# A change to a kernel

A Trainium2 kernel in raw Bass. Each change is traced through the code before it is run; then its result is given, and at the end why.

## The inputs

From the reference program:

~~~python
D_MODEL = 1024
BATCH = 1
SEQ = 256
DEPTH = 2
HEAD_DIM = 64
CHUNK = 64
Q_BLOCK = 128
N_HEADS_A = 8
N_HEADS_B = 8
N_HEADS_C = 8
N_HEADS_D = 8
N_KV_D = 2
LEFT_CHUNKS_C = 8
REL_CLIP = 128
WINDOW_D = 128
WINDOW_CHUNKS_D = WINDOW_D // CHUNK
D_FF = 2816
D_PLE = 256
EPS = 1e-6
NEG = -1e30
A_W = N_HEADS_A * HEAD_DIM
B_W = N_HEADS_B * HEAD_DIM
C_W = N_HEADS_C * HEAD_DIM
D_W = N_HEADS_D * HEAD_DIM
KV_W = N_KV_D * HEAD_DIM
MIX_EVEN = A_W + B_W
MIX_ODD = C_W + D_W
IN_EVEN = 3 * A_W + N_HEADS_A + 3 * B_W
IN_ODD = 3 * C_W + D_W + 2 * KV_W
kernel_name = 'hybrid_streaming_fox_sb_chunk_swa'
_drawn_inputs = setup_inputs
def setup_inputs(seed: int = 0) -> dict:
    key = jax.random.key(seed)
    ks = jax.random.split(key, 24)
    f32 = jnp.float32
    ne = (DEPTH + 1) // 2
    no = DEPTH // 2
    def w(k, shape, fan_in):
        return jax.random.normal(k, shape, f32) * fan_in ** -0.5
    def gain(k, shape):
        return 1.0 + 0.01 * jax.random.normal(k, shape, f32)
    return {
        'x': jax.random.normal(ks[0], (BATCH, SEQ, D_MODEL), f32),
        'p': jax.random.normal(ks[1], (DEPTH, BATCH, SEQ, D_PLE), f32),
        'ln_ffn1': gain(ks[2], (DEPTH, D_MODEL)),
        'w_ffn1_gu': w(ks[3], (DEPTH, D_MODEL, 2 * D_FF), D_MODEL),
        'w_ffn1_down': w(ks[4], (DEPTH, D_FF, D_MODEL), D_FF),
        'ln_mix': gain(ks[5], (DEPTH, D_MODEL)),
        'w_in_even': w(ks[6], (ne, D_MODEL, IN_EVEN), D_MODEL),
        'b_forget': 1.0 + 5.0 * jax.random.uniform(ks[7], (ne, N_HEADS_A), f32),
        'w_out_even': w(ks[8], (ne, MIX_EVEN, D_MODEL), MIX_EVEN),
        'w_in_odd': w(ks[9], (no, D_MODEL, IN_ODD), D_MODEL),
        'rel_bias': 0.1 * jax.random.normal(ks[10], (no, N_HEADS_C, 2 * REL_CLIP + 1), f32),
        'sinks': 0.5 * jax.random.normal(ks[11], (no, N_HEADS_D), f32),
        'w_out_odd': w(ks[12], (no, MIX_ODD, D_MODEL), MIX_ODD),
        'ln_ffn2': gain(ks[13], (DEPTH, D_MODEL)),
        'w_ffn2_gu': w(ks[14], (DEPTH, D_MODEL, 2 * D_FF), D_MODEL),
        'w_ffn2_down': w(ks[15], (DEPTH, D_FF, D_MODEL), D_FF),
        'ln_ple': gain(ks[16], (DEPTH, D_MODEL)),
        'w_ple_gate': w(ks[17], (DEPTH, D_MODEL, D_MODEL), D_MODEL),
        'w_ple_proj': w(ks[18], (DEPTH, D_PLE, D_MODEL), D_PLE),
        'ln_final': gain(ks[19], (D_MODEL,)),
    }
def setup_inputs(seed=0):
    import zlib
    import numpy as np
    out = dict(_drawn_inputs(seed))
    spreads = {}
    factors = {'ln_ffn1': 8.0,
     'ln_mix': 8.0,
     'rel_bias': 31.774,
     'sinks': 7.806,
     'ln_ffn2': 8.0,
     'ln_ple': 64.0,
     'ln_final': 32.215}
    for name, (base, spread) in spreads.items():
        noise = np.random.default_rng([zlib.crc32(name.encode()), seed]).standard_normal(out[name].shape)
        drawn = base * np.exp(spread * noise) if base else spread * noise
        out[name] = __import__('jax').numpy.asarray(drawn.astype(out[name].dtype))
    for name, factor in factors.items():
        out[name] = (out[name] * factor).astype(out[name].dtype)
    return out
~~~

## The kernel

This version passes the check below. Parts that the changes do not touch are left out, as marked.

~~~python
from contextlib import ExitStack
import concourse.bass as bass
from concourse import mybir
ALU = mybir.AluOpType
ACT = mybir.ActivationFunctionType
AX_X = mybir.AxisListType.X
F32 = mybir.dt.float32
F32R = mybir.dt.float32r
BF16 = mybir.dt.bfloat16
I32 = mybir.dt.int32
P = 128
D_MODEL, SEQ, D_FF, D_PLE, DEPTH = 1024, 256, 2816, 256, 2
HD = 64
HEADS = 8
GROUP_W = HEADS * HD
CHUNK = 64
REL_CLIP = 128
KD = D_MODEL // P
KF = D_FF // P
KPLE = D_PLE // P
TOK = SEQ // P
EPS = 1e-6
BIG = 1e30
RING = 4
CH = KD * 256
# ... lines 26 to 29 left out
SCALE = HD ** -0.5
class Phase:
    def __init__(self, kind, layer, which, c0, chunks, units):
        self.kind, self.layer, self.which, self.c0, self.chunks = kind, layer, which, c0, chunks
# ... lines 34 to 37 left out
        for kind, which, chunks, unit in (
            ("gu", 0, 2 * KF // 2, CH // 2), ("down", 0, 2 * KD, CH_DOWN // 2),
            ("in", 0, 12 if layer == 0 else 9, CH // 2), ("out", 0, 4, CH // 2),
            ("gu", 1, 2 * KF // 2, CH // 2), ("down", 1, 2 * KD, CH_DOWN // 2),
            ("proj", 0, 1, CH // 2), ("gate", 0, 4, CH // 2),
        ):
# ... lines 44 to 51 left out
        scale = -SCALE if neg else SCALE
# ... lines 53 to 75 left out
X_BANK = 2
# ... lines 77 to 80 left out
    for ph in phases:
# ... lines 82 to 103 left out
def trunk(nc, x, p, ln_ffn1, w_ffn1_gu, w_ffn1_down, ln_mix, w_in_even, b_forget, w_out_even, w_in_odd,
# ... lines 105 to 108 left out
    for ph in phases:
# ... lines 110 to 116 left out
    with ExitStack() as ctx:
        def sb(name, shape, dt):
            return ctx.enter_context(nc.sbuf_tensor(name, shape, dt))
        def sem(name):
            return ctx.enter_context(nc.semaphore(name))
        xT = sb("xT", [P, KD, SEQ], F32)
        xsA = sb("xsA", [P, KD, 2, SEQ], F32R)
        raw = sb("raw", [P, RING, CH], F32)
        wsp = sb("wsp", [P, RING, 2, CH], F32R)
        with ExitStack() as region:
            osp = region.enter_context(nc.sbuf_tensor("osp", [P, KD, 2, SEQ], F32R))
            qT = region.enter_context(nc.sbuf_tensor("qT", [P, 8, SEQ], F32))
            kT = region.enter_context(nc.sbuf_tensor("kT", [P, 8, SEQ], F32))
# ... lines 130 to 132 left out
        with ExitStack() as region:
            xin = region.enter_context(nc.sbuf_tensor("xin", [P, TOK, D_MODEL], F32))
            gin = region.enter_context(nc.sbuf_tensor("gin", [P, P], F32))
            proj = region.enter_context(nc.sbuf_tensor("proj", [P, KD, SEQ], F32))
            yT = region.enter_context(nc.sbuf_tensor("yT", [P, KD, SEQ], F32))
            yN = region.enter_context(nc.sbuf_tensor("yN", [P, TOK, D_MODEL], F32))
            rel_sb = region.enter_context(nc.sbuf_tensor("rel_sb", [HEADS, 3 * P], F32))
# ... lines 140 to 142 left out
        with ExitStack() as region:
            pin = region.enter_context(nc.sbuf_tensor("pin", [P, TOK, D_PLE], F32))
            gain_rows = region.enter_context(nc.sbuf_tensor("gain_rows", [P, D_MODEL], F32))
            region.enter_context(nc.sbuf_tensor("pin_pad", [P, 6 * 2 * SEQ - TOK * D_PLE - D_MODEL], F32))
            psp = region.enter_context(nc.sbuf_tensor("psp", [P, KPLE, 2, SEQ], F32R))
# ... lines 148 to 155 left out
        ident = sb("ident", [P, P], F32)
        cumtri = sb("cumtri", [P, 2 * P], F32)
        negtri = sb("negtri", [P, P], F32)
        negones = sb("negones", [P, P], F32)
        gains = sb("gains", [P, (4 * DEPTH + 1) * KD], F32)
# ... lines 161 to 167 left out
        ssum = sb("ssum", [P, 2], F32)
        rstd = sb("rstd", [P, SEQ], F32)
        rdiag = sb("rdiag", [P, TOK, P], F32)
# ... lines 171 to 175 left out
        rfin = sb("rfin", [P, TOK], F32)
        wf_raw = sb("wf_raw", [P, KD, HEADS], F32)
        wf = sb("wf", [P, 2, KD, HEADS], F32R)
        bf = sb("bf", [P, HEADS], F32)
        nsink = sb("nsink", [P, HEADS], F32)
        fl = sb("fl", [P, TOK, HEADS], F32)
        fa = sb("fa", [P, TOK, HEADS], F32)
        logf = sb("logf", [P, TOK, HEADS], F32)
        fcum = sb("fcum", [P, TOK, HEADS], F32)
        negmax = sb("negmax", [P, 2, 2], F32)
        rowsum = sb("rowsum", [P, 4, 2], F32)
        rinv = sb("rinv", [P, 4, 2], F32)
        ps = ctx.enter_context(nc.psum_tensor("ps", [P, 8, 512], F32))
        BANK_S, BANK_PT, BANK_F = 4, 6, 7
        BANK_O = (3, 7)
        BANK_COL, BANK_ROW = 7, 6
        landed = [sem(f"landed{s}") for s in range(RING)]
        hi = sem("hi")
# ... lines 194 to 201 stand in the diff
        gains_t, gains_ready = sem("gains_t"), sem("gains_ready")
        gu_cross, gu_sum, gu_norm = sem("gu_cross"), sem("gu_sum"), sem("gu_norm")
        gu_silu, gu_prod, gu_hi, gu_lo = sem("gu_silu"), sem("gu_prod"), sem("gu_hi"), sem("gu_lo")
        resid, xs_hi, xs_lo = sem("resid"), sem("xs_hi"), sem("xs_lo")
        sq_ready, sq_added = sem("sq_ready"), sem("sq_added")
        col_done, row_done = sem("col_done"), sem("row_done")
        nstep, rcol_ready, rdiag_ready, rstd_ready = sem("nstep"), sem("rcol_ready"), sem("rdiag_ready"), sem("rstd_ready")
        qk_ready, v_ready = sem("qk_ready"), sem("v_ready")
        f_biased = sem("f_biased")
        wf_hi, wf_lo, fl_done, f_step, f_act = sem("wf_hi"), sem("wf_lo"), sem("fl_done"), sem("f_step"), sem("f_act")
        half_resid, tile_half = sem("half_resid"), sem("tile_half")
        fcum_done, fk_done, bias_ready = sem("fcum_done"), sem("fk_done"), sem("bias_ready")
        chunk_bias, chunk_mask = sem("chunk_bias"), sem("chunk_mask")
        sink_set = sem("sink_set")
        k_swapped = sem("k_swapped")
        scores_done, logits_ready = sem("scores_done"), sem("logits_ready")
        exp_done, pt_done, pt_ready = sem("exp_done"), sem("pt_done"), sem("pt_ready")
        sb_abs, sb_e, sb_log, sb_sp, incl_done, sb_a = sem("sb_abs"), sem("sb_e"), sem("sb_log"), sem("sb_sp"), sem("incl_done"), sem("sb_a")
        norm_step, probs_ready, pv_done = sem("norm_step"), sem("probs_ready"), sem("pv_done")
        os_hi, os_lo = sem("os_hi"), sem("os_lo")
        p_t, p_hi, p_lo = sem("p_t"), sem("p_hi"), sem("p_lo")
        proj_ready, g_norm, g_sig, g_prod = sem("proj_ready"), sem("g_norm"), sem("g_sig"), sem("g_prod")
        in_gain, x_natural, row_gate, row_prod, row_sum = sem("in_gain"), sem("x_natural"), sem("row_gate"), sem("row_prod"), sem("row_sum")
        row_squared, row_scaled, rfin_ready = sem("row_squared"), sem("row_scaled"), sem("rfin_ready")
        y_low, y_high, stored = sem("y_low"), sem("y_high"), sem("stored")
# ... lines 227 to 233 stand in the diff
            col = (norm % 4) * DEPTH * KD + (norm // 4) * KD + m if norm < 4 * DEPTH else 4 * DEPTH * KD + m
            return gains[:, col:col + 1]
        def stream(norm):
            return xsB if norm == 4 else xsA
        heads = [(layer, group, h) for layer in range(DEPTH) for group in range(2) for h in range(HEADS)]
        is_sb = [layer == 0 and group == 1 for layer, group, h in heads]
        soft_no = [sum(not s for s in is_sb[:g]) for g in range(len(heads))]
        stick_no = [sum(is_sb[:g]) for g in range(len(heads))]
        def head_q(g):
            _, group, h = heads[g]
            r = HD * (h % 2)
            return slice(r, r + HD), 4 * group + h // 2
# ... lines 246 to 250 left out
        def keys_of(t):
            return slice(0, P) if t == 0 else slice(P, LOGITS)
        def prob_cols(t, sink=0):
            first, n = ((0, P), (P + 1, 2 * P))[t]
# ... lines 255 to 285 left out
        def weight_source(ph, r):
            i = ph.layer
            if ph.kind == "gu":
                w = (w_ffn1_gu, w_ffn2_gu)[ph.which]
                pair, up = r
                return w[i].rearrange("(k p) n -> p k n", p=P)[:, :, bass.ds(pair * 256 + up * D_FF, 256)]
            if ph.kind == "down":
                w = (w_ffn1_down, w_ffn2_down)[ph.which]
                m, half = r
                return w[i].rearrange("(k p) n -> p k n", p=P)[:, half * (KF // 2):(half + 1) * (KF // 2), bass.ds(m * P, P)]
            if ph.kind == "in":
                w = (w_in_even, w_in_odd)[i]
                if i == 1 and r >= 6:
                    r = (8, 6, 7)[r - 6]
                col = r * 256 + (HEADS if i == 0 and r >= 6 else 0)
                return w[0].rearrange("(k p) n -> p k n", p=P)[:, :, col:col + 256]
            if ph.kind == "out":
                w = (w_out_even, w_out_odd)[i]
                return w[0].rearrange("(k p) n -> p k n", p=P)[:, :, r * 256:(r + 1) * 256]
            if ph.kind == "gate":
                return w_ple_gate[i].rearrange("(k p) n -> p k n", p=P)[:, :, r * 256:(r + 1) * 256]
            return w_ple_proj[i].rearrange("(k p) n -> p k n", p=P)
        block = ctx.enter_context(nc.Block())
        @block.sync
        def _(sp):
            def load(ph, r, c, lap=0):
                if not (isinstance(lap, int) and c < RING):
                    sp.wait_ge(lo, 2 * (c - RING) + 2 + 2 * RING * lap)
# ... lines 314 to 333 stand in the diff
                    for r in range(ph.chunks - 2, ph.chunks):
                        load(ph, (r // 2, r % 2), c0 + r)
                elif ph.kind == "down":
                    with sp.Fori(0, ph.chunks // RING) as i:
                        for r in range(RING):
                            load(ph, (2 * i + r // 2, r % 2), c0 + r, lap=i)
                else:
                    for r in range(ph.chunks):
                        load(ph, r, c0 + r)
            out_rows = out[0].rearrange("(t p) d -> p t d", p=P)
            for t in range(TOK):
                sp.wait_ge(y_high, t + 1)
                sp.dma_start(out_rows[:, t, D_MODEL // 2:], yN[:, t, D_MODEL // 2:]).then_inc(stored, 16)
            sp.wait_ge(stored, 2 * 16 * TOK)
        @block.gpsimd
        def _(pool):
            made = [0]
            def const(ins):
                made[0] += 1
                ins.then_inc(consts, 1)
            def settle():
                pool.wait_ge(consts, made[0])
# ... lines 356 to 414 left out
        def _(act):
            ptr = [0]
            def split_unit(u, ph, lap=0):
                c, half = u // 2, u % 2
# ... lines 419 to 421 left out
                if half == 0 and not (u == 0 and isinstance(lap, int)) or u == 1 and isinstance(lap, int):
                    act.wait_ge(landed[s], 16 * (c // RING + 1) + 16 * lap)
                if half == 0:
                    if c >= RING:
                        act.wait_ge(tile_done, tile_end[c - RING] + 2 * RING * lap)
                act.activation(wsp[:, s, 0, half * n:(half + 1) * n], raw[:, s, half * n:(half + 1) * n],
                               ACT.Copy).then_inc(hi, 1)
            def phase_of(u):
                return [ph for ph in phases if ph.c0 <= u // 2][-1]
            def advance(to):
                while ptr[0] < min(to, 2 * n_chunks):
                    split_unit(ptr[0], phase_of(ptr[0]))
                    ptr[0] += 1
            state = {"T": 0}
            def hidden_step(F, T, b, f, units):
                act.wait_ge(tile_done, T)
                act.activation(cross[:], ps[:, b:b + 3:2, SEQ:], ACT.Copy).then_inc(gu_cross, 1)
# ... lines 439 to 443 left out
                act.activation(hff[:, f, 0, :], hidden[:], ACT.Copy).then_inc(gu_hi, 1)
            def gate_up(ph):
                F0, c0, T0 = ph.F0, ph.c0, state["T"]
# ... lines 447 to 457 left out
                with act.Fori(0, laps) as i:
                    for j in range(RING):
                        f = 2 + j
                        units = tuple((lambda q=ptr[0] + 2 * j + h: split_unit(q, ph, lap=i)) for h in range(2))
                        hidden_step(F0 + f + RING * i, T0 + 4 * (f // 2) + f % 2 + 3 + 2 * RING * i, gu_bank(f),
                                    RING * i + f, units)
                ptr[0] += 2 * RING * laps
# ... lines 465 to 467 left out
            def next_tile():
                state["T"] += 1
                act.wait_ge(tile_done, state["T"])
            def new_stream(norm, m):
                R = KD * norm + m
                act.wait_ge(resid, R + 1)
                act.activation(stream(norm)[:, m, 0, :], xT[:, m], ACT.Copy, scale=gain(norm, m)).then_inc(xs_hi, 1)
                if R >= KD + 2:
                    act.wait_ge(sq_added, R - KD - 1)
                act.activation(sq[:, R % 2], xT[:, m], ACT.Square).then_inc(sq_ready, 1)
            nc.scalar.preload_act_table_set("silu_and_others")
            for n, g in enumerate((ln_ffn1, ln_mix, ln_ffn2, ln_ple)):
# ... lines 480 to 512 stand in the diff
                    new_stream(norm, m)
                    if m < KD - 1:
                        advance(2 * (ph.c0 + 2 * m + 6))
            def mixer_in(ph, norm):
                if ph.layer == 1:
                    act.wait_ge(tile_done, state["T"])
                    src = bass.AP(rel_scratch, 0, [[1, P], [3 * P, HEADS], [1, 257]])
                    act.dma_start(hankel[:], src).then_inc(rel_back, 16)
                for n, (chunk, col, what, idx, scale) in enumerate(IN_TILES[ph.layer]):
                    next_tile()
                    if is_v(what):
                        if what == "v":
                            group, j, t = idx
                            start, w = GROUP_W * group + 256 * j, 256
                        else:
                            t, start, w = idx, GROUP_W, P
                        act.wait_ge(rcol_ready, norm + 1)
                        act.activation(vN[:, t, start:start + w], ps[:, in_bank(n), 0:w], ACT.Copy,
                                       scale=rcol[:, t:t + 1]).then_inc(v_ready, 1)
# ... lines 532 to 537 left out
                    if ph.layer == 1 and n == 3:
                        act.wait_ge(rel_back, 16)
                        for col, far in ((0, P), (P, 2 * P), (2 * P, P)):
                            act.activation(bias[:, :, col:col + P], hankel[:, :, far:far - P:-1], ACT.Copy,
                                           scale=-1.0).then_inc(chunk_bias, 1)
                    if ph.layer == 0 and n == 0:
                        nc.scalar.preload_act_table_set("natural_log_exp_and_others")
                        act.wait_ge(f_step, 2)
                        act.activation(fa[:], fa[:], ACT.Exp, scale=-1.0).then_inc(f_act, 1)
# ... lines 547 to 551 left out
            def weights_of(g):
# ... lines 553 to 555 left out
                for t in range(TOK):
                    act.wait_ge(logits_ready, 2 * b + t + 1)
                    row = probs[:, s, prob_cols(t, swa)]
                    act.activation(row, row, ACT.Exp, bias=negmax[:, s, t:t + 1], scale=-1.0,
                                   accum_out=rowsum[:, g % 4, t:t + 1]).then_inc(exp_done, 1)
            def attention_step(layer, i):
                first, n = 2 * HEADS * layer, 2 * HEADS
                g = first + i
                if 3 <= i and i % 2 == 1:
                    pair = (g - 3) // 2
                    act.wait_ge(pv_done, 2 * pair + 2)
                    act.activation(osp[:, pair % KD, 0, :], ps[:, BANK_O[pair % 2], 0:SEQ], ACT.Copy).then_inc(os_hi, 1)
# ... lines 568 to 672 left out
        def _(dve):
# ... lines 674 to 682 left out
            def advance(to):
                while ptr[0] < min(to, 2 * n_chunks):
                    split_unit(ptr[0], phase_of(ptr[0]))
                    ptr[0] += 1
# ... lines 687 to 702 left out
            def gate_up(ph):
                F0, T0 = ph.F0, state["T"]
# ... lines 705 to 723 left out
            def next_tile():
                state["T"] += 1
                dve.wait_ge(tile_done, state["T"])
            def low_part(norm, m):
                R = KD * norm + m
                dve.wait_ge(xs_hi, R + 1)
                xs = stream(norm)
                dve.wait_ge(resid, R + 1)
                dve.scalar_tensor_tensor(xs[:, m, 1, :], xT[:, m], gain(norm, m), xs[:, m, 0, :].bitcast(F32),
                                         ALU.mult, ALU.subtract).then_inc(xs_lo, 1)
            def inverse_root(norm):
# ... lines 735 to 740 left out
                else:
                    dve.wait_ge(sq_nat, TOK)
                sums = ps[:, BANK_COL, 0:TOK] if norm else ssum[:]
                step(dve.tensor_scalar(var[:], sums, 1.0 / D_MODEL, EPS, ALU.mult, ALU.add))
                dve.tensor_scalar(nhalf[:], var[:], -0.5, None, ALU.mult).then_inc(nstep, 1)
                state["n"] += 1
                step(dve.tensor_scalar(rcol[:].bitcast(I32), var[:].bitcast(I32), 1, None, ALU.logical_shift_right))
                step(dve.tensor_scalar(rcol[:].bitcast(I32), rcol[:].bitcast(I32), -1.0, float(MAGIC), ALU.mult, ALU.add))
                def square_term(t):
                    y = rcol[:, t:t + 1]
                    return dve.tensor_scalar(rtmp[:, t:t + 1], y, y, nhalf[:, t:t + 1], ALU.mult, ALU.mult)
                def corrected(t):
                    y = rcol[:, t:t + 1]
                    return dve.tensor_scalar(y, rtmp[:, t:t + 1], 1.5, y, ALU.add, ALU.mult)
                for turn in range(3):
                    square_term(0)
                    step(square_term(1))
                    corrected(0)
                    last = corrected(1)
                    if turn < 2:
                        step(last)
                last.then_inc(rcol_ready, 1)
                dve.wait_ge(rcol_ready, norm + 1)
                if norm == 7:
# ... lines 765 to 790 stand in the diff
            dve.tensor_scalar(nsink[:], nsink[:], -1.0, None, ALU.mult).then_inc(f_step, 1)
            dve.wait_ge(wf_hi, 1)
            dve.tensor_tensor(wf[:, 1], wf_raw[:], wf[:, 0].bitcast(F32), ALU.subtract).then_inc(wf_lo, 1)
            def down(ph, norm):
                dve.wait_ge(resid, KD)
                for m in range(KD):
                    next_tile()
                    dve.scalar_tensor_tensor(tile_s[:], ps[:, m % 2, 0:SEQ], 0.5, xT[:, m], ALU.mult, ALU.add).then_inc(tile_half, 1)
                    state["h"] += 1
                    dve.wait_ge(tile_half, state["h"])
                    dve.scalar_tensor_tensor(xT[:, m], ps[:, m % 2, SEQ:], 0.5, tile_s[:], ALU.mult, ALU.add).then_inc(resid, 1)
                    if m < KD - 1:
                        advance(ptr[0] + 1)
                    low_part(norm, m)
                    if m < KD - 1:
                        advance(2 * (ph.c0 + 2 * m + 6))
            def forget_gate():
                fp = ps[:, BANK_F, 0:TOK * 2 * HEADS].rearrange("p (t s h) -> p t s h", t=TOK, s=2)
                dve.wait_ge(fl_done, 1)
                for t in range(TOK):
                    last = dve.scalar_tensor_tensor(fl[:, t], fp[:, t, 0], rcol[:, t:t + 1], bf[:], ALU.mult, ALU.add)
                last.then_inc(f_biased, 1)
                dve.wait_ge(f_biased, 1)
                for t in range(TOK):
                    last = dve.scalar_tensor_tensor(fl[:, t], fp[:, t, 1], rcol[:, t:t + 1], fl[:, t], ALU.mult, ALU.add)
# ... lines 816 to 819 left out
                dve.scalar_tensor_tensor(logf[:], fl[:], 0.0, fa[:], ALU.min, ALU.subtract).then_inc(f_step, 1)
            def mixer_in(ph, norm):
                for n, (chunk, col, what, idx, scale) in enumerate(IN_TILES[ph.layer]):
# ... lines 823 to 826 left out
                    if not is_v(what):
                        dst = (qT if what == "q" else kT)[:, idx, :]
                        if ph.layer == 1 and what == "q" and idx >= 4:
                            dve.wait_ge(dist_done, N_DIST)
                            scale = swa_scale[:, idx - 4:idx - 3]
                        dve.scalar_tensor_tensor(dst, ps[:, bank, 0:SEQ], scale, rstd[:], ALU.mult, ALU.mult).then_inc(qk_ready, 1)
# ... lines 833 to 836 left out
                    if ph.layer == 0 and n == 3:
                        dve.wait_ge(fcum_done, 1)
                        dve.tensor_copy(fcum[:], ps[:, BANK_F, 0:TOK * HEADS].rearrange("p (t h) -> p t h", t=TOK)).then_inc(f_step, 1)
# ... lines 840 to 857 left out
            def logits(g):
                layer, _, h = heads[g]
# ... lines 860 to 1023 left out
        def _(pe):
            reader = {}
            def reuse(bank):
                if bank in reader:
                    pe.wait_ge(*reader[bank])
# ... lines 1029 to 1036 left out
            def wide_product(bank, weights, moving, first, last, ready=None):
                whi, wlo = weights
                if ready is not None:
                    pe.wait_ge(*ready)
                pe.matmul(ps[:, bank, :], whi, moving.rearrange("p s t -> p (s t)"), start=first, stop=False)
                return pe.matmul(ps[:, bank, SEQ:], wlo, moving[:, 0, :], start=False, stop=last)
            def chunk_w(slot, k, col, width=256):
                base = k * width + col
                return wsp[:, slot, 0, base:base + P], wsp[:, slot, 1, base:base + P]
            def tile8(bank, slot, col, xs, xs_base=None, sem_=None, form=product, halves=None, mid=None):
                for k in range(KD):
                    if mid is not None and k == KD // 2:
                        mid()
                    if halves is not None and k % (KD // 2) == 0:
                        pe.wait_ge(lo, 2 * halves + 1 + k // (KD // 2))
                    ready = (sem_, xs_base + k + 1) if xs_base is not None else None
                    mm = form(bank, chunk_w(slot, k, col), xs[:, k], k == 0, k == KD - 1, ready)
                mm.then_inc(tile_done, 1)
                return mm
            def column_sums(norm):
                pe.wait_ge(sq_added, KD * norm)
                if norm in (2, 6):
                    pe.wait_ge(os_lo, KD * (1 + norm // 6))
                for t in range(TOK):
                    mm = pe.matmul(ps[:, BANK_COL, t:t + 1], sqsum[:, t * P:(t + 1) * P], cumtri[:, 2 * P - 1:2 * P],
                                   start=True, stop=True)
                mm.then_inc(col_done, 1)
            def spread_rows(norm):
                if norm == 2 or norm == 6:
# ... lines 1066 to 1078 stand in the diff
                        for n in range(2):
                            if ks[0] == 0:
                                reuse(n)
                            for k in ks:
                                ready = (xs_lo, KD * norm + k + 1) if n == 0 else None
                                mm = wide_product(n, chunk_w(c0 % RING, k, n * P), xs[:, k], k == 0, k == KD - 1, ready)
# ... lines 1085 to 1100 stand in the diff
                pe.wait_ge(rstd_ready, norm + 1)
# ... lines 1102 to 1115 stand in the diff
                half = KF // 2
                R0 = KD * (norm + 1)
                def row_tile(m, lap=0):
                    bank = m % 2
                    for part in range(2):
                        c = ph.c0 + 2 * m + part
                        chunk_ready(c, lap)
                        for k in range(half):
                            f = part * half + k
                            ready = (gu_lo, ph.F0 + f + 1) if m == 0 else None
                            mm = wide_product(bank, chunk_w(c % RING, k, 0, P), hff[:, f], f == 0, f == KF - 1, ready)
                    mm.then_inc(tile_done, 1)
                for m in range(2):
                    reuse(m)
                    row_tile(m)
                with pe.Fori(0, KD // 2 - 1) as i:
                    for m in (2, 3):
                        pe.wait_ge(resid, R0 + m - 1 + 2 * i)
# ... lines 1134 to 1136 left out
            def token_tile(out_, t, xs, weights):
                for k in range(KD):
# ... lines 1139 to 1142 left out
                    mm = pe.matmul(out_, xlo, w[:, 0], start=False, stop=k == KD - 1)
                return mm
            def forget_logits(xs):
                pe.wait_ge(wf_lo, 1)
                for t in range(TOK):
                    out_ = ps[:, BANK_F, 2 * HEADS * t:2 * HEADS * (t + 1)]
                    for k in range(KD):
                        mm = pe.matmul(out_, xs[:, k, 0, t * P:(t + 1) * P], wf[:, :, k, :], start=k == 0, stop=True,
                                       skip_group_check=k > 0)
                        mm = pe.matmul(out_[:, 0:HEADS], xs[:, k, 1, t * P:(t + 1) * P], wf[:, 0, k, :], start=False,
                                       stop=True, skip_group_check=True)
                mm.then_inc(fl_done, 1)
# ... lines 1155 to 1167 left out
            def mixer_in(ph, norm):
                xs = stream(norm)
# ... lines 1170 to 1289 left out
            def out_half(ph, m, half, norm):
# ... lines 1291 to 1293 left out
                for k in range(KD // 2):
                    f = KD // 2 * half + k
                    ready = (os_lo, KD * ph.layer + f + 1) if m == 0 else None
                    mm = product(bank, chunk_w(c % RING, f, (m % 2) * P), osp[:, f], k == 0, k == KD // 2 - 1, ready)
                mm.then_inc(tile_done, 1)
                reader[bank] = (half_resid, KD * ph.layer + m + 1) if half == 0 else (resid, KD * (norm + 1) + m + 1)
            def mixer_out(ph, norm):
# ... lines 1301 to 1305 left out
                for m in range(KD):
                    out_half(ph, m, 1, norm)
                    if m == 5:
                        pe.wait_ge(in_p, 16 * (ph.layer + 1))
                        for k in range(KPLE):
                            for t in range(TOK):
                                mm = pe.transpose(ps[:, 5, k * SEQ + t * P:k * SEQ + (t + 1) * P], pin[:, t, k * P:(k + 1) * P], ident[:])
                        mm.then_inc(p_t, 1)
            def ple(ph_proj, ph_gate, norm):
                for kind, m in PLE_TILES:
# ... lines 1316 to 1319 left out
                    if kind == "p":
                        if m == 0:
                            pe.wait_ge(p_lo, ph_proj.layer + 1)
                        for k in range(KPLE):
                            mm = product(bank, chunk_w(c % RING, k, m * P, D_MODEL), psp[:, k], k == 0, k == KPLE - 1)
                        mm.then_inc(tile_done, 1)
# ... lines 1326 to 1332 left out
            def ple_rows(ph_proj, ph_gate, norm):
                xs, c = stream(norm), ph_proj.c0
                pe.wait_ge(p_lo, ph_proj.layer + 1)
                chunk_ready(c)
                for i, (t, half) in enumerate(PROJ_ROWS):
# ... lines 1338 to 1340 left out
                    for k in range(KPLE):
                        first = k * D_MODEL + half * D_MODEL // 2
# ... lines 1343 to 1346 left out
                        mm = pe.matmul(out_, plo, whi, start=False, stop=k == KPLE - 1)
                    mm.then_inc(tile_done, 1)
                    reader[bank] = (proj_ready, KD * ph_proj.layer + 2 * i + 2)
                    if i == 2:
                        column_sums(norm)
                pe.wait_ge(resid, KD * (norm + 1))
                for t in range(TOK):
                    for m in range(KD):
                        mm = pe.transpose(ps[:, X_BANK + 2 * t + m // 4, (m % 4) * P:(m % 4 + 1) * P], xT[:, m, t * P:(t + 1) * P], ident[:])
                mm.then_inc(x_natural, 1)
                pe.wait_ge(xs_lo, KD * (norm + 1))
                for i, (t, r) in enumerate(GATE_ROWS):
                    bank, c = ROW_BANKS[(i + 1) % 3], ph_gate.c0 + r
                    chunk_ready(c)
                    reuse(bank)
                    view = wsp[:, c % RING, :, 0:KD * 256].rearrange("p s (k n) -> p s k n", k=KD)
# ... lines 1363 to 1387 stand in the diff
                if ph.kind == "gu":
                    gate_up(ph, norm)
                elif ph.kind == "down":
                    down(ph, norm)
                    norm += 1
                elif ph.kind == "in":
                    mixer_in(ph, norm)
                elif ph.kind == "out":
                    mixer_out(ph, norm)
                    norm += 1
                elif ph.kind == "proj" and ph.layer == DEPTH - 1:
# ... lines 1399 to 1402 left out
_INS = ['x', 'p', 'ln_ffn1', 'w_ffn1_gu', 'w_ffn1_down', 'ln_mix', 'w_in_even', 'b_forget', 'w_out_even', 'w_in_odd',
        'rel_bias', 'sinks', 'w_out_odd', 'ln_ffn2', 'w_ffn2_gu', 'w_ffn2_down', 'ln_ple', 'w_ple_gate', 'w_ple_proj',
# ... lines 1405 to 1420 left out
~~~

## The check

Each version is built for the chip and then run in the instruction-level simulator with its race detector on. The run must end, and the outputs must be finite and agree with the reference within bounds. A version can fail by a data race, a semaphore race, a deadlock, NaN or inf, wrong values, a read of memory that it has not written, or a refusal by the build. The simulator fills memory that was never written with NaN and refuses most reads of bytes that still belong to an earlier tile.

## Change 1, to the kernel above

~~~diff
--- before.py
+++ after.py
@@ -194,8 +194,9 @@
         lo = sem("lo")
         tile_done = sem("tile_done")
         in_g, in_p, in_small = sem("in_g"), sem("in_p"), sem("in_small")
-        in_x = [sem(f"in_x{t}") for t in range(TOK)]
+        in_x = [sem(f"in_x{b}") for b in range(2)]
         in_g0, in_w0, x_turned, sq_nat = sem("in_g0"), sem("in_w0"), sem("x_turned"), sem("sq_nat")
+        quarter_hi, quarter_lo = sem("quarter_hi"), sem("quarter_lo")
         in_rel, rel_out, rel_back, rel_ext = sem("in_rel"), sem("rel_out"), sem("rel_back"), sem("rel_ext")
         consts = sem("consts")
         dist_abs, dist_done = sem("dist_abs"), sem("dist_done")
@@ -227,7 +228,16 @@
         N_CONSTS, N_IDENT = 18, 2
         N_DIST = 4 + HEADS
         GU_START = 2
-        WARM, WARM_2 = 12, 16
+        WARM_GAINS, WARM_X, WARM_REST = 8, 2, 2
+        X_BANK_0 = 4
+        COPY_ORDER = (3, 0, 1, 2)
+        def x_home(m):
+            return X_BANK_0 + 2 * (m // 4) + m % 2, slice(m % 4 // 2 * SEQ, (m % 4 // 2 + 1) * SEQ)
+        def row_bank(norm):
+            return 7 if norm == 0 else BANK_ROW
+        def quarter(q):
+            first = CH // 2 + q * CH // 4
+            return slice(first, first + CH // 4)
         def gu_bank(f):
             return 4 * (f // 2 % 2) + f % 2
         def gain(norm, m):
@@ -314,20 +324,26 @@
                 k, n = (KF // 2, P) if ph.kind == "down" else (KPLE, D_MODEL) if ph.kind == "proj" else (KD, 256)
                 dst = raw[:, c % RING, 0:k * n].rearrange("p (k n) -> p k n", k=k)
                 if isinstance(lap, int) and c == 0:
-                    sp.dma_start(dst[:, 0:k // 2], weight_source(ph, r)[:, 0:k // 2]).then_inc(in_w0, 16)
-                    sp.dma_start(dst[:, k // 2:], weight_source(ph, r)[:, k // 2:]).then_inc(landed[0], 16)
-                    sp.wait_ge(consts, N_CONSTS)
-                    sp.dma_start(rel_sb[:, 0:2 * REL_CLIP + 1], rel_bias[0]).then_inc(in_rel, 16)
+                    half = k // 2
+                    sp.dma_start(dst[:, 0:half], weight_source(ph, r)[:, 0:half]).then_inc(in_w0, 16)
+                    for b in range(2):
+                        cols = slice(b * D_MODEL // 2, (b + 1) * D_MODEL // 2)
+                        sp.dma_start(xin[:, :, cols], x_rows[:, :, cols]).then_inc(in_x[b], 16)
+                    sp.dma_start(dst[:, half:], weight_source(ph, r)[:, half:]).then_inc(landed[0], 16)
                 else:
                     sp.dma_start(dst, weight_source(ph, r)).then_inc(landed[c % RING], 16)
             x_rows = x[0].rearrange("(t p) d -> p t d", p=P)
-            for t in range(TOK):
-                sp.dma_start(xin[:, t, :], x_rows[:, t, :]).then_inc(in_x[t], 16)
             for ph in phases:
                 c0 = ph.c0
                 if ph.kind == "gu":
                     for r in range(RING):
                         load(ph, (r // 2, r % 2), c0 + r)
+                    if c0 == 0:
+                        sp.dma_start(wf_raw[:], w_in_even[0].rearrange("(k p) n -> p k n", p=P)[:, :, 3 * GROUP_W:3 * GROUP_W + HEADS]).then_inc(in_small, 16)
+                        sp.dma_start(bf[:], b_forget.broadcast_to([P, HEADS])).then_inc(in_small, 16)
+                        sp.dma_start(nsink[:], sinks.broadcast_to([P, HEADS])).then_inc(in_small, 16)
+                        sp.wait_ge(consts, N_CONSTS)
+                        sp.dma_start(rel_sb[:, 0:2 * REL_CLIP + 1], rel_bias[0]).then_inc(in_rel, 16)
                     with sp.Fori(0, (ph.chunks - RING - 2) // RING) as i:
                         for r in range(RING):
                             load(ph, (2 * i + (r + RING) // 2, r % 2), c0 + RING + r, lap=i)
@@ -480,33 +496,38 @@
                 rows = DEPTH * KD
                 act.dma_start(gin[n * rows:(n + 1) * rows, :], g.rearrange("l (k p) -> (l k) p", p=P)).then_inc(in_g if n else in_g0, 16)
             act.dma_start(gin[4 * DEPTH * KD:(4 * DEPTH + 1) * KD, :], ln_final.rearrange("(k p) -> k p", p=P)).then_inc(in_g, 16)
-            act.dma_start(wf_raw[:], w_in_even[0].rearrange("(k p) n -> p k n", p=P)[:, :, 3 * GROUP_W:3 * GROUP_W + HEADS]).then_inc(in_small, 16)
-            act.dma_start(bf[:], b_forget.broadcast_to([P, HEADS])).then_inc(in_small, 16)
-            act.dma_start(nsink[:], sinks.broadcast_to([P, HEADS])).then_inc(in_small, 16)
+            def first_copies(b):
+                m = 4 * (b // 2) + b % 2
+                act.wait_ge(xs_lo, KD)
+                act.activation(xT[:, m:m + 3:2, :], ps[:, X_BANK_0 + b, :].rearrange("p (m t) -> p m t", m=2), ACT.Copy).then_inc(resid, 2)
+            advance(1)
+            act.wait_ge(gains_ready, 1)
+            for m in range(KD):
+                bank, cols = x_home(m)
+                if m % 4 < 2:
+                    act.wait_ge(x_turned, 2 * (m // 4) + m % 2 + 1)
+                else:
+                    act.wait_ge(xs_lo, m - 1)
+                act.activation(xsA[:, m, 0, :], ps[:, bank, cols], ACT.Copy, scale=gain(0, m)).then_inc(xs_hi, 1)
+                if m == 4:
+                    act.wait_ge(landed[0], 16)
+                    act.activation(wsp[:, 0, 0, quarter(0)], raw[:, 0, quarter(0)], ACT.Copy).then_inc(quarter_hi, 1)
+                if m == 5:
+                    act.activation(wsp[:, 0, 0, quarter(1)], raw[:, 0, quarter(1)], ACT.Copy).then_inc(hi, 1)
+                    ptr[0] += 1
+            advance(6)
+            first_copies(COPY_ORDER[0])
+            first_copies(COPY_ORDER[1])
             for t in range(TOK):
-                act.wait_ge(in_x[t], 16)
                 act.activation(yN[:, t, :], xin[:, t, :], ACT.Square, accum_out=ssum[:, t:t + 1]).then_inc(sq_nat, 1)
-            def first_copies(b):
-                act.wait_ge(xs_lo, 2 * b + 2)
-                act.activation(xT[:, 2 * b:2 * b + 2, :], ps[:, 2 + b, :].rearrange("p (m t) -> p m t", m=2), ACT.Copy).then_inc(resid, 2)
-            act.wait_ge(gains_ready, 1)
-            for b in range(4):
-                act.wait_ge(x_turned, b + 1)
-                for m in (2 * b, 2 * b + 1):
-                    act.activation(xsA[:, m, 0, :], ps[:, 2 + b, (m % 2) * SEQ:(m % 2 + 1) * SEQ], ACT.Copy,
-                                   scale=gain(0, m)).then_inc(xs_hi, 1)
-                advance(min(b + 1, 2))
-            advance(4)
-            first_copies(0)
-            first_copies(1)
+            advance(7)
+            first_copies(COPY_ORDER[2])
+            advance(8)
+            first_copies(COPY_ORDER[3])
             act.wait_ge(in_small, 48)
             act.activation(wf[:, 0], wf_raw[:], ACT.Copy).then_inc(wf_hi, 1)
-            advance(6)
-            first_copies(2)
-            first_copies(3)
             act.wait_ge(rel_ext, 1)
             act.dma_start(rel_scratch.ap(), rel_sb[:]).then_inc(rel_out, 16)
-            advance(2 * RING)
             def down(ph, norm):
                 for m in range(KD):
                     state["T"] += 1
@@ -765,26 +786,37 @@
                     return
                 for t in range(TOK):
                     dve.tensor_scalar(rdiag[:, t], ident[:], rcol[:, t:t + 1], None, ALU.mult).then_inc(rdiag_ready, 1)
+                if norm == 0:
+                    advance(7)
                 dve.wait_ge(row_done, norm + 1)
-                dve.tensor_scalar(rstd[:], ps[:, BANK_ROW, 0:SEQ], -1.0, None, ALU.mult).then_inc(rstd_ready, 1)
+                dve.tensor_scalar(rstd[:], ps[:, row_bank(norm), 0:SEQ], -1.0, None, ALU.mult).then_inc(rstd_ready, 1)
                 dve.wait_ge(rstd_ready, norm + 1)
             dve.memset(rtmp[:], 0.0).then_inc(gu_sum, GU_START)
             dve.wait_ge(gains_t, 1)
-            dve.tensor_copy(gains[:, 0:DEPTH * KD], ps[:, 6, 0:DEPTH * KD]).then_inc(gains_ready, 1)
+            dve.tensor_copy(gains[:, 0:DEPTH * KD], ps[:, 2, 0:DEPTH * KD]).then_inc(gains_ready, 1)
+            advance(1)
             dve.wait_ge(gains_ready, 1)
-            for b in range(4):
-                dve.wait_ge(xs_hi, 2 * b + 2)
-                for m in (2 * b, 2 * b + 1):
-                    dve.scalar_tensor_tensor(xsA[:, m, 1, :], ps[:, 2 + b, (m % 2) * SEQ:(m % 2 + 1) * SEQ], gain(0, m),
-                                             xsA[:, m, 0, :].bitcast(F32), ALU.mult, ALU.subtract).then_inc(xs_lo, 1)
-                advance(min(b + 1, 2))
+            for m in range(KD):
+                dve.wait_ge(xs_hi, m + 1)
+                bank, cols = x_home(m)
+                dve.scalar_tensor_tensor(xsA[:, m, 1, :], ps[:, bank, cols], gain(0, m), xsA[:, m, 0, :].bitcast(F32),
+                                         ALU.mult, ALU.subtract).then_inc(xs_lo, 1)
+                if m == 4:
+                    dve.wait_ge(quarter_hi, 1)
+                    dve.tensor_tensor(wsp[:, 0, 1, quarter(0)], raw[:, 0, quarter(0)], wsp[:, 0, 0, quarter(0)].bitcast(F32),
+                                      ALU.subtract).then_inc(quarter_lo, 1)
+                if m == 5:
+                    dve.wait_ge(hi, 2)
+                    dve.tensor_tensor(wsp[:, 0, 1, quarter(1)], raw[:, 0, quarter(1)], wsp[:, 0, 0, quarter(1)].bitcast(F32),
+                                      ALU.subtract).then_inc(lo, 1)
+                    ptr[0] += 1
             dve.wait_ge(gains_t, 2)
-            dve.tensor_copy(gains[:, DEPTH * KD:], ps[:, 7, DEPTH * KD:(4 * DEPTH + 1) * KD]).then_inc(gains_ready, 1)
-            advance(4)
+            dve.tensor_copy(gains[:, DEPTH * KD:], ps[:, 3, DEPTH * KD:(4 * DEPTH + 1) * KD]).then_inc(gains_ready, 1)
+            advance(6)
             inverse_root(0)
+            advance(8)
             dve.wait_ge(in_rel, 16)
             dve.tensor_copy(rel_sb[:, 257:], rel_sb[:, 256:257].broadcast_to([HEADS, 3 * P - 257])).then_inc(rel_ext, 1)
-            advance(6)
             dve.wait_ge(consts, N_CONSTS)
             dve.tensor_scalar(dist_swa[:].bitcast(I32), dist_swa[:].bitcast(I32), NO_SIGN, None, ALU.bitwise_and).then_inc(dist_abs, 1)
             dve.wait_ge(in_small, 48)
@@ -1066,13 +1098,36 @@
                     pe.wait_ge(pt_ready, soft_no[-1] + 1 if norm == 6 else HEADS)
                 for t in range(TOK):
                     pe.wait_ge(rdiag_ready, 2 * norm + t + 1)
-                    mm = pe.matmul(ps[:, BANK_ROW, t * P:(t + 1) * P], negones[:], rdiag[:, t], start=True, stop=True)
+                    mm = pe.matmul(ps[:, row_bank(norm), t * P:(t + 1) * P], negones[:], rdiag[:, t], start=True, stop=True)
                 mm.then_inc(row_done, 1)
             def chunk_ready(c, lap=0):
                 pe.wait_ge(lo, 2 * c + 2 + 2 * RING * lap)
+            def first_tiles(ph, xs):
+                for k in range(KD):
+                    if k % 4 == 0:
+                        pe.wait_ge(lo, 1 + k // 4) if k < 4 else pe.wait_ge(quarter_lo, 1)
+                    if k == 6:
+                        pe.wait_ge(lo, 2)
+                    for n in range(2):
+                        mm = wide_product(n, chunk_w(0, k, n * P), xs[:, k], k == 0, k == KD - 1, (xs_lo, k + 1) if n == 0 else None)
+                        if k == KD - 1:
+                            mm.then_inc(tile_done, 1)
+                for r in range(1, RING):
+                    for n in range(2):
+                        bank = 4 * (r // 2) + 2 * (r % 2) + n
+                        reuse(bank)
+                        if bank == 7:
+                            pe.wait_ge(rstd_ready, 1)
+                        turn = r == 2 and n == 1
+                        if turn:
+                            pe.wait_ge(resid, 2)
+                        tile8(bank, r, n * P, xs, form=wide_product, halves=r if n == 0 else None,
+                              mid=(lambda: spread_rows(0)) if turn else None)
             def gate_up(ph, norm):
                 c0, F0 = ph.c0, ph.F0
                 xs = stream(norm)
+                if norm == 0:
+                    first_tiles(ph, xs)
                 if norm == 4:
                     chunk_ready(c0)
                     for ks in (range(KD - 2), range(KD - 2, KD)):
@@ -1085,16 +1140,14 @@
                             if k == KD - 1:
                                 mm.then_inc(tile_done, 1)
                     column_sums(norm)
-                for r in range(norm == 4, 2):
-                    if norm or r:
-                        chunk_ready(c0 + r)
+                for r in range(norm == 4, 2 if norm else 0):
+                    chunk_ready(c0 + r)
                     for n in range(2):
                         bank = 2 * r + n
                         reuse(bank)
                         tile8(bank, (c0 + r) % RING, n * P, xs, KD * norm if (r, n) == (0, 0) else None, xs_lo,
-                              form=wide_product, halves=c0 if norm == 0 and (r, n) == (0, 0) else None,
-                              mid=lambda: spread_rows(norm) if norm == 4 and n else None)
-                        if (r, n) == (0, 0) and norm:
+                              form=wide_product, mid=lambda: spread_rows(norm) if norm == 4 and n else None)
+                        if (r, n) == (0, 0):
                             column_sums(norm)
                         if (r, n) == (1, 0) and norm != 4:
                             spread_rows(norm)
@@ -1102,14 +1155,19 @@
                 pe.wait_ge(resid, KD)
                 if ph.which == 1:
                     pe.wait_ge(p_lo, ph.layer + 1)
-                with pe.Fori(0, (ph.chunks - 2) // RING) as i:
+                def chunk_tiles(r, lap):
+                    c, pair = c0 + 2 + r, 1 + r // 2
+                    chunk_ready(c, lap)
+                    for n in range(2):
+                        if r % 2 == 0:
+                            pe.wait_ge(gu_sum, F0 + 2 * (pair - 2) + n + 1 + GU_START + RING * lap)
+                        tile8(gu_bank(2 * pair) + 2 * (r % 2) + n, c % RING, n * P, xs, form=wide_product)
+                if norm == 0:
+                    for r in range(2, RING):
+                        chunk_tiles(r, 0)
+                with pe.Fori(1 if norm == 0 else 0, (ph.chunks - 2) // RING) as i:
                     for r in range(RING):
-                        c, pair = c0 + 2 + r, 1 + r // 2
-                        chunk_ready(c, lap=i)
-                        for n in range(2):
-                            if r % 2 == 0:
-                                pe.wait_ge(gu_sum, F0 + 2 * (pair - 2) + n + 1 + GU_START + RING * i)
-                            tile8(gu_bank(2 * pair) + 2 * (r % 2) + n, c % RING, n * P, xs, form=wide_product)
+                        chunk_tiles(r, i)
                 for b in range(4):
                     reader[b] = (gu_sum, F0 + KF - 1 + b % 2 + GU_START)
             def down(ph, norm):
@@ -1363,25 +1421,32 @@
                     token_tile(ps[:, bank, 0:SEQ], t, xs, lambda k: view[:, :, k, :]).then_inc(tile_done, 1)
                     reader[bank] = (row_gate, i + 1)
             pe.wait_ge(consts, N_IDENT)
-            for _ in range(WARM):
-                pe.matmul(ps[:, 0, 0:P], ident[:], ident[:], start=True, stop=True)
+            def warm(n):
+                for _ in range(n):
+                    pe.matmul(ps[:, 0, 0:P], ident[:], ident[:], start=True, stop=True)
+            warm(WARM_GAINS)
             first = DEPTH * KD
             pe.wait_ge(in_g0, 16)
-            pe.transpose(ps[:, 6, 0:first], gin[0:first, :], ident[0:first, 0:first]).then_inc(gains_t, 1)
-            for t in range(TOK):
-                pe.wait_ge(in_x[t], 16)
-                for m in range(KD):
-                    col = (m % 2) * SEQ + t * P
-                    mm = pe.transpose(ps[:, 2 + m // 2, col:col + P], xin[:, t, m * P:(m + 1) * P], ident[:])
-                    if t == TOK - 1 and m % 2 == 1:
+            pe.transpose(ps[:, 2, 0:first], gin[0:first, :], ident[0:first, 0:first]).then_inc(gains_t, 1)
+            warm(WARM_X)
+            for b in range(2):
+                pe.wait_ge(in_x[b], 16)
+                for m in (4 * b, 4 * b + 2, 4 * b + 1, 4 * b + 3):
+                    bank, cols = x_home(m)
+                    for t in range(TOK):
+                        col = cols.start + t * P
+                        mm = pe.transpose(ps[:, bank, col:col + P], xin[:, t, m * P:(m + 1) * P], ident[:])
+                    if m % 4 >= 2:
                         mm.then_inc(x_turned, 1)
+                if b == 0:
+                    warm(WARM_REST)
             pe.wait_ge(in_g, 16 * 4)
             G = (4 * DEPTH + 1) * KD
-            pe.transpose(ps[:, 7, 0:G], gin[0:G, :], ident[0:G, 0:G]).then_inc(gains_t, 1)
-            for _ in range(WARM_2):
-                pe.matmul(ps[:, 0, 0:P], ident[:], ident[:], start=True, stop=True)
-            for b in range(4):
-                reader[2 + b] = (resid, 2 * b + 2)
+            pe.transpose(ps[:, 3, 0:G], gin[0:G, :], ident[0:G, 0:G]).then_inc(gains_t, 1)
+            for b in range(2):
+                reader[2 + b] = (gains_ready, b + 1)
+            for n, b in enumerate(COPY_ORDER):
+                reader[X_BANK_0 + b] = (resid, 2 * n + 2)
             pe.wait_ge(consts, N_CONSTS)
             norm = 0
             for n, ph in enumerate(phases):
~~~

### Trace

1. Hunks in order.
 - Semaphores: `in_x` is indexed by column half; `quarter_hi` and `quarter_lo` are new.
 - Helpers: `x_home`, `row_bank`, `quarter`, `COPY_ORDER`, warm counts.
 - SP: x loads go between the halves of chunk 0; `wf_raw`, `bf`, `nsink` and `rel_sb` loads follow the first RING chunks.
 - ACT start: new order of `xsA` high parts, quarters of unit 1, copies to `xT`, squares.
 - DVE start: same order for low parts; gains from banks 2 and 3; extra `advance` calls; `rstd` from bank 7.
 - PE: `spread_rows` bank, `first_tiles`, the `gate_up` ranges, the peeled lap, transposes into banks 4 to 7, the `reader` table.

2. SP loads. `x_rows` is bound before `load` is first called. Chunks 0 to 3 have int lap and c < RING, so none waits on `lo`. `in_x[b]` covers columns 512b to 512b+511 of both token tiles. The three small loads give `in_small` 48, which is the value waited on. `rel_sb` still follows `sp.wait_ge(consts, N_CONSTS)`. That wait sits before chunk 4 but after everything that early PE, ACT and DVE work needs, so no cycle shows through it.

3. PE transposes. For b=0 the order is m=0,2,1,3. `x_home(0)` is bank 4 columns 0:256, `x_home(2)` is bank 4 columns 256:512, and 1 and 3 are bank 5. Increments come at m=2 (value 1) and m=3 (value 2), each once its bank is full. For b=1, m=6 gives 3 (bank 6) and m=7 gives 4 (bank 7). ACT waits `2 * (m // 4) + m % 2 + 1`: 1, 2, 3, 4 for m=0, 1, 4, 5. The bank is whole before its first read.

4. Can ACT and DVE meet in one bank? The Trainium skill's PSUM page counts even read against read as a collision in one bank and quadrant. ACT's m=2 read of bank 4 waits `xs_lo >= m - 1` = 1, so DVE has left m=0. m=3 waits 2, m=6 waits 5, m=7 waits 6. DVE's m waits `xs_hi, m + 1`. While DVE reads m=1 (bank 5), ACT may read m=2 (bank 4). At m=4 ACT moves to bank 6 while DVE is in 4 or 5. No shared bank remains.

5. Chunk 0 weights. CH=2048, so `quarter(0)` is 1024:1536 (k=4,5) and `quarter(1)` is 1536:2048 (k=6,7). ACT waits `landed[0]` 16 before quarter 0; unit 0 still goes through `split_unit`, whose first wait for u=0 lies in omitted lines. `hi` becomes 1 then 2; DVE waits `quarter_hi` 1 and `hi` 2; `lo` becomes 1 then 2. PE waits lo 1 at k=0, `quarter_lo` 1 at k=4, lo 2 at k=6, so every column is ready before use. `ptr` is 2 on both engines afterwards, matching the unit count.
 The reload of raw slot 0 waits lo 2, which DVE's second quarter raises after its first on the strict FIFO engine.

6. Cycle in that stretch? ACT m=6 needs xs_lo 5, which DVE gives before waiting `quarter_hi`. ACT m=7 needs xs_lo 6: DVE passes quarter 0, which ACT issued after m=4. DVE then needs hi 2, issued by ACT after m=5. DVE's `advance(1)` precedes its low parts and needs hi 1, which ACT issues before waiting on gains. No cycle.

7. Copies to `xT`. `first_copies(3)` has m=5, slice 5:8:2, tiles 5 and 7, read from bank 7; b=0 gives 0 and 2 from bank 4; b=1 gives 1 and 3 from bank 5; b=2 gives 4 and 6 from bank 6. All wait xs_lo 8. `resid` steps 2, 4, 6, 8 for banks 7, 4, 5, 6, and `reader` has exactly those values. `first_tiles` calls `reuse` on 4 (4), 5 (6), 6 (8), 7 (2).
 The squares lost their `in_x` waits. ACT has passed x_turned 4, whose PE instruction followed both `in_x` waits, so `xin` is ordered. Later squares also mean later reads of `xin`; its visible overlay, osp, is filled in the mixer, long after `rcol` needed the squares.

8. Banks 2 and 3. Gains go to bank 2 and bank 3, read with `gains_ready` 1 and 2; `reuse(2)` and `reuse(3)` wait those values. DVE reads bank 3 columns 16:72, which the 72-column transpose wrote. Closed.

9. Bank 7 as row bank. At r=2, n=1, PE has waited resid 2 (bank 7 copied) and `mid` runs `spread_rows(0)` at k=4 of bank 5's group. A `start=True` there clears bits of bank 7 only, so bank 5's sum survives. DVE reads bank 7 and raises `rstd_ready` 1; PE waits that before writing bank 7 at r=3, n=1. Order holds.

10. Cycle across engines? PE at bank 4 needs lo 5 and 6: DVE `advance(6)` comes before `inverse_root(0)`. Bank 5 needs resid 6, the third copy, after ACT `advance(7)`, which needs only landed data. `rdiag` needs `sq_nat` 2, which ACT gives before that copy. DVE `advance(7)` needs hi 7 from ACT. Bank 6 needs resid 8, after ACT `advance(8)`, also free of PE. PE's r=3 needs lo 7 and 8: 7 precedes the `row_done` wait, and 8 follows `rstd_ready`, whose `row_done` PE raised at r=2. ACT's `rel_ext` wait comes last and DVE reaches it after `in_rel`. It drains.

11. Tile counts. Chunk 0 gives two `tile_done`, chunks 1 to 3 two each: 8. The old lap 0 covered r=0..3 (chunks 2 to 5); now r=2,3 are peeled and `Fori(1, 5)` starts at lap 1. Chunk 2 on banks 4,5 and chunk 3 on 6,7 agree with `gu_bank(2)=4`. The peeled r=2 waits gu_sum 3 and 4 on banks 0 and 1, chunk 4 waits lo 10; lap 1, r=0 waits chunk 2's lo 6+8=14, that is chunk 6. The last lap, i=4, r=3 reaches chunk 21, the last of 22.
 For norm 0 the old loop is `range(False, 0)`, empty, and `column_sums` for other norms keeps its place.

12. DVE enters `gate_up` with `ptr` 8 where it had 6. Its prologue is left out. `advance` takes an absolute target and skips units already done, and ACT already entered with 8; a relative target in those lines cannot be ruled out.

13. Operands: new ACT and DVE instructions read PSUM or SBUF in fp32 and write SBUF; PE alone writes PSUM. Two added semaphores are small growth.

14. No fault is found on the printed lines. The riskiest new access is `spread_rows(0)` into bank 7 amid x data; `pe.wait_ge(resid, 2)` and `pe.wait_ge(rstd_ready, 1)` close it. The remaining doubt is the omitted DVE `gate_up` prologue. The forecast is a pass.

Verdict before the run: it passes the check (chance of passing: 82 in 100).

### Result

The version passed the check. It also gave the right result on a Trainium2 chip.

## Why change 1 passed

A near version failed with a data race:

~~~text
PsumBankConflict: PSUM bank conflict (core 0): DVE READ(ps) and the earlier Activation READ(ps) both use PSUM bank 4, partitions 0-31, and nothing orders them: the earlier instruction is Activation instruction #8 and engine DVE is only synchronized with Activation instructions through #7.
Prior Instruction I-819 : ACT Activation wait:S[x_turned]>=1 out=[dt.float32r@xsA_set+512:[[4096, 128], [1, 256]]] in=[dt.float32@ps_set+2304:[[4096, 128], [1, 256]], 0, dt.float32@gains_set+1:[[72, 128], [1, 1]], 0] func=ActivationFunctionType.Copy  update:S[xs_hi]++1
[cut]
~~~

From that version to this one:

~~~diff
--- before.py
+++ after.py
@@ -232,4 +232,6 @@
         X_BANK_0 = 4
         COPY_ORDER = (3, 0, 1, 2)
+        def x_home(m):
+            return X_BANK_0 + 2 * (m // 4) + m % 2, slice(m % 4 // 2 * SEQ, (m % 4 // 2 + 1) * SEQ)
         def row_bank(norm):
             return 7 if norm == 0 else BANK_ROW
@@ -496,12 +498,16 @@
             act.dma_start(gin[4 * DEPTH * KD:(4 * DEPTH + 1) * KD, :], ln_final.rearrange("(k p) -> k p", p=P)).then_inc(in_g, 16)
             def first_copies(b):
-                act.wait_ge(xs_lo, 2 * b + 2)
-                act.activation(xT[:, 2 * b:2 * b + 2, :], ps[:, X_BANK_0 + b, :].rearrange("p (m t) -> p m t", m=2), ACT.Copy).then_inc(resid, 2)
+                m = 4 * (b // 2) + b % 2
+                act.wait_ge(xs_lo, KD)
+                act.activation(xT[:, m:m + 3:2, :], ps[:, X_BANK_0 + b, :].rearrange("p (m t) -> p m t", m=2), ACT.Copy).then_inc(resid, 2)
             advance(1)
             act.wait_ge(gains_ready, 1)
             for m in range(KD):
-                act.wait_ge(x_turned, m // 2 + 1)
-                act.activation(xsA[:, m, 0, :], ps[:, X_BANK_0 + m // 2, (m % 2) * SEQ:(m % 2 + 1) * SEQ], ACT.Copy,
-                               scale=gain(0, m)).then_inc(xs_hi, 1)
+                bank, cols = x_home(m)
+                if m % 4 < 2:
+                    act.wait_ge(x_turned, 2 * (m // 4) + m % 2 + 1)
+                else:
+                    act.wait_ge(xs_lo, m - 1)
+                act.activation(xsA[:, m, 0, :], ps[:, bank, cols], ACT.Copy, scale=gain(0, m)).then_inc(xs_hi, 1)
                 if m == 4:
                     act.wait_ge(landed[0], 16)
@@ -793,6 +799,7 @@
             for m in range(KD):
                 dve.wait_ge(xs_hi, m + 1)
-                dve.scalar_tensor_tensor(xsA[:, m, 1, :], ps[:, X_BANK_0 + m // 2, (m % 2) * SEQ:(m % 2 + 1) * SEQ], gain(0, m),
-                                         xsA[:, m, 0, :].bitcast(F32), ALU.mult, ALU.subtract).then_inc(xs_lo, 1)
+                bank, cols = x_home(m)
+                dve.scalar_tensor_tensor(xsA[:, m, 1, :], ps[:, bank, cols], gain(0, m), xsA[:, m, 0, :].bitcast(F32),
+                                         ALU.mult, ALU.subtract).then_inc(xs_lo, 1)
                 if m == 4:
                     dve.wait_ge(quarter_hi, 1)
@@ -1425,9 +1432,10 @@
             for b in range(2):
                 pe.wait_ge(in_x[b], 16)
-                for m in range(4 * b, 4 * b + 4):
+                for m in (4 * b, 4 * b + 2, 4 * b + 1, 4 * b + 3):
+                    bank, cols = x_home(m)
                     for t in range(TOK):
-                        col = (m % 2) * SEQ + t * P
-                        mm = pe.transpose(ps[:, X_BANK_0 + m // 2, col:col + P], xin[:, t, m * P:(m + 1) * P], ident[:])
-                    if m % 2 == 1:
+                        col = cols.start + t * P
+                        mm = pe.transpose(ps[:, bank, col:col + P], xin[:, t, m * P:(m + 1) * P], ident[:])
+                    if m % 4 >= 2:
                         mm.then_inc(x_turned, 1)
                 if b == 0:
~~~

The place where the near version broke is the opening, where ACT writes `xsA` high parts and DVE follows one tile behind, both reading x out of `ps`. The near version put tiles m and m+1, for even m, in one bank: `X_BANK_0 + m // 2`. Its message names ACT's read at `ps_set+2304` = 4·512+256, bank 4, second half, with `wait:S[x_turned]>=1`, so m=1. The DVE read is not printed. It is likely m=0, released by `dve.wait_ge(xs_hi, m + 1)` at 1, which covers ACT only through m=0.

The rule comes from the message: two engines may not read one bank and partitions unordered. The Trainium skill's PSUM page says the same of the chip, read against read included.

Here `x_home` puts m=0 and 2 in bank 4, 1 and 3 in 5, 4 and 6 in 6, 5 and 7 in 7. ACT's next tile is therefore in another bank than DVE's. When ACT returns to a bank, `act.wait_ge(xs_lo, m - 1)` requires DVE to have finished tile m-2. DVE's own `xs_hi` wait covers the reverse direction. The PE order `(4 * b, 4 * b + 2, 4 * b + 1, 4 * b + 3)` fills each bank before its `x_turned` increment, and the copies wait `xs_lo` KD.

The trace in hindsight. The forecast was right. Step 4 decided it: it asked whether ACT and DVE meet in one bank and closed that with the `xs_lo` waits 1, 2, 5 and 6 against the banks of `x_home`. It did not single out ACT at m=1 beside DVE at m=0, the near version's likely pair, but its banks 5 and 4 cover it. Step 3 supports it with `x_turned` 1 to 4. No step that decides the result is false. Step 7's list of overlays of `xin` is incomplete: `hankel` and `hff`, whose declarations are not printed, lie over `xin` too. Step 12 rested on the omitted DVE `gate_up` prologue, and step 5 on omitted first lines of `split_unit`; the pass settles both doubts for this check.

To carry over. When two engines read the same PSUM data one tile apart, list the bank of each tile and check that the leading engine is in another bank or waits for the follower, since reads against reads also conflict.
